# A change to a kernel

A Trainium2 kernel in Tile for eight cores. Each change is traced through the code before it is run; then its result is given, and at the end why.

## The inputs

From the reference program:

~~~python
D_MODEL = 2048
BATCH = 1
SEQ = 512
DEPTH = 1
D_MIX = D_MODEL
CHUNK = 128
SGU_GROUPS = 8
SGU_DIM = (D_MIX // 2) // SGU_GROUPS
SGU_WIDTH = SGU_GROUPS * SGU_DIM
HEAD_DIM = 64
N_Q_HEADS = (D_MIX // 2) // HEAD_DIM
N_KV_HEADS = 2
WINDOW = 128
ATTN_WIDTH = N_Q_HEADS * HEAD_DIM
KV_WIDTH = N_KV_HEADS * HEAD_DIM
IN_WIDTH = 2 * SGU_WIDTH + ATTN_WIDTH + 2 * KV_WIDTH
PEER_HEADS = 8
N_KEYS = 128
N_EXPERTS = N_KEYS * N_KEYS
PEER_TOPK = 16
D_QUERY = 256
EXPERT_BLOCK = 128
EPS = 1e-6
kernel_name = "hybrid_gmlp_swa_sink_peer_block"
_first_inputs = setup_float32
_narrow_inputs = setup_float32
_drawn_inputs = setup_float32
def setup_float32(seed: int = 0) -> dict:
    key = jax.random.key(0)
    ks = jax.random.split(key, 16)
    L = DEPTH
    def nrm(k, shape, scale):
        return jax.random.normal(k, shape, jnp.float32) * scale
    return {
        "x": nrm(ks[0], (BATCH, SEQ, D_MODEL), 1.0),
        "norm1_g": 1.0 + nrm(ks[1], (L, D_MODEL), 0.01),
        "w_in": nrm(ks[2], (L, D_MODEL, IN_WIDTH), D_MODEL ** -0.5),
        "sgu_ln_g": 1.0 + nrm(ks[3], (L, SGU_GROUPS, SGU_DIM), 0.01),
        "sgu_ln_b": nrm(ks[4], (L, SGU_GROUPS, SGU_DIM), 0.01),
        "w_spatial": nrm(ks[5], (L, SGU_GROUPS, CHUNK, CHUNK), CHUNK ** -0.5),
        "b_spatial": 1.0 + nrm(ks[6], (L, SGU_GROUPS, CHUNK), 0.01),
        "attn_sinks": nrm(ks[7], (L, N_Q_HEADS), 0.5),
        "w_out": nrm(ks[8], (L, D_MIX, D_MODEL), D_MIX ** -0.5),
        "norm2_g": 1.0 + nrm(ks[9], (L, D_MODEL), 0.01),
        "w_query": nrm(ks[10], (L, D_MODEL, PEER_HEADS * D_QUERY), D_MODEL ** -0.5),
        "sub_keys": nrm(ks[11], (L, 2, N_KEYS, D_QUERY // 2), (D_QUERY // 2) ** -0.5),
        "expert_down": nrm(ks[12], (L, N_EXPERTS, D_MODEL), D_MODEL ** -0.5),
        "expert_up": nrm(ks[13], (L, N_EXPERTS, D_MODEL), PEER_HEADS ** -0.5),
        "norm_f_g": 1.0 + nrm(ks[14], (D_MODEL,), 0.01),
    }
def setup_float32(seed=0):
    import zlib
    import numpy as np
    out = dict(_first_inputs(seed))
    spreads = {}
    factors = {}
    for name, (base, spread) in spreads.items():
        noise = np.random.default_rng([zlib.crc32(name.encode()), seed]).standard_normal(out[name].shape)
        drawn = base * np.exp(spread * noise) if base else spread * noise
        out[name] = __import__('jax').numpy.asarray(drawn.astype(out[name].dtype))
    for name, factor in factors.items():
        out[name] = (out[name] * factor).astype(out[name].dtype)
    return out
def setup_float32(seed=0):
    out = dict(_narrow_inputs(seed))
    wider = {'norm1_g': 4.32,
     'sgu_ln_g': 7.29,
     'sgu_ln_b': 7.58,
     'b_spatial': 5.83,
     'attn_sinks': 11.51,
     'norm2_g': 3.79,
     'norm_f_g': 6.27}
    for name, times in wider.items():
        mean = out[name].mean()
        out[name] = (mean + times * (out[name] - mean)).astype(out[name].dtype)
    return out
def setup_float32(seed=0):
    import zlib
    import numpy as np
    out = dict(_drawn_inputs(seed))
    spreads = {}
    factors = {}
    for name, (base, spread) in spreads.items():
        noise = np.random.default_rng([zlib.crc32(name.encode()), seed]).standard_normal(out[name].shape)
        drawn = base * np.exp(spread * noise) if base else spread * noise
        out[name] = __import__('jax').numpy.asarray(drawn.astype(out[name].dtype))
    for name, factor in factors.items():
        out[name] = (out[name] * factor).astype(out[name].dtype)
    return out
def setup_inputs():
    return {k: jnp.asarray(v).astype(jnp.bfloat16) for k, v in setup_float32(0).items()}
~~~

## The kernel

This version passes the check below. Parts that the changes do not touch are left out, as marked.

~~~python
from contextlib import ExitStack
import concourse.bass as bass
import concourse.tile as tile
from concourse import mybir
BF = mybir.dt.bfloat16
F32 = mybir.dt.float32
U32 = mybir.dt.uint32
ALU = mybir.AluOpType
ACTF = mybir.ActivationFunctionType
AX = mybir.AxisListType
ALL = ("core_a", "core_b", "hbm")
GROUPS = [list(range(8))]
EPS = 1e-6
NEG = -1e30
MARK = -3e38
ON_PE = (0, 1)
def input_shard_spec():
    return {
        "sgu_ln_g": (None, ALL, None),
        "sgu_ln_b": (None, ALL, None),
        "w_spatial": (None, ALL, None, None),
        "b_spatial": (None, ALL, None),
# ... lines 23 to 29 left out
def kernel(tc, ins, outs):
# ... lines 31 to 40 left out
    with es:
# ... lines 42 to 44 left out
        P = es.enter_context(tc.sbuf_pool(name="persist", bufs=1))
        PS = es.enter_context(tc.psum_pool(name="ps", bufs=1))
        def pg(shape=(128, 512), dt=F32, name="pg"):
            return PS.tile(list(shape), dt, name=name, tag="g", bufs=4)
        def pt(shape=(128, 1024), dt=BF, name="pt"):
            return PS.tile(list(shape), dt, name=name, tag="t", bufs=2)
        def pd(shape=(128, 1024), dt=BF, name="pd"):
            return PS.tile(list(shape), dt, name=name, tag="d", bufs=2)
        ident = P.tile([128, 128], BF, name="ident")
        blk1 = P.tile([128, 128], BF, name="blk1")
        half = P.tile([128, 1], F32, name="half")
        dT = [P.tile([128, 16, 128], BF, name=f"dT{i}") for i in range(16)]
        h2T = P.tile([128, 2, 8, 2, 256], BF, name="h2T")
        x2 = P.tile([128, 4, 256], BF, name="x2")
        gf = P.tile([128, 256], BF, name="gf")
        skT = P.tile([128, 2, 128], BF, name="skT")
        qTr = P.tile([128, 2, 512], BF, name="qTr")
        rbc2 = P.tile([128, 512], BF, name="rbc2")
        xt = P.tile([128, 4, 256], BF, name="xt")
        xr = P.tile([128, 2, 512], BF, name="xr")
        p1 = ExitStack()
        A = p1.enter_context(tc.sbuf_pool(name="p1", bufs=1))
        gsm = A.tile([16, 128], BF, name="gsm")
        wsp = A.tile([128, 128], BF, name="wsp")
        g2s = A.tile([1, 256], BF, name="g2s")
        bsp = A.tile([1, 128], BF, name="bsp")
        snk = A.tile([128, 2], BF, name="snk")
        lng = A.tile([128, 2, 128], BF, name="lng")
        sk = A.tile([128, 2, 128], BF, name="sk")
        wo = A.tile([128, 16, 256], BF, name="wo")
        xo = A.tile([128, 4, 256], BF, name="xo")
        wq = A.tile([128, 16, 256], BF, name="wq")
        dns = []
        def load_dn():
            i = len(dns)
            if 3 <= i < 5:
                dn = dflat[i + 11]
            else:
                dn = P.tile([128, 2048], BF, name="dn", tag="dn", bufs=3)[:]
            src = down_d[128 * i:128 * (i + 1), :]
            if i in ON_PE:
                nc.sync.dma_start(out=dn, in_=src)
            else:
                for e in range(4):
                    nc.sync.dma_start(out=dn[:, 512 * e:512 * (e + 1)],
                                      in_=src[32 * e:32 * (e + 1)].rearrange("a (g c) -> g a c", g=4))
            dns.append(dn)
        def dp_pe(i, hf):
            tp = pt(name="dp")
            v = dns[i].rearrange("e (p k) -> e k p", k=16)
            for k in range(8):
                nc.tensor.transpose(tp[:, 128 * k:128 * (k + 1)], v[:, 8 * hf + k], ident[:])
            return i, hf, tp
        def dp_ev(st, eng="a"):
            i, hf, tp = st
            dst = dT[i][:, 8 * hf:8 * hf + 8, :].rearrange("p k e -> p (k e)")
            if eng == "a":
                nc.scalar.copy(dst, tp[:])
            else:
                nc.vector.tensor_copy(dst, tp[:])
        def dpv(i, hf):
            v = dns[i].rearrange("p (e b k) -> p k e b", e=4, k=16)
            nc.vector.transpose(dT[i][:, 8 * hf:8 * hf + 8, :].rearrange("p k (e a) -> p k e a", e=4),
                                v[:, 8 * hf:8 * hf + 8])
        onef = A.tile([128, 128], F32, name="onef")
        oneb = A.tile([128, 128], BF, name="oneb")
        identf = A.tile([128, 128], F32, name="identf")
        mask = A.tile([128, 2, 256], BF, name="mask")
        kz = [A.tile([128, 512], BF, name=f"kz{h}") for h in range(2)]
        io_p = A.tile([128, 128], mybir.dt.int32, name="io_p")
        io_f = A.tile([128, 128], F32, name="io_f")
        g1T = A.tile([128, 16], F32, name="g1T")
        ss = A.tile([128, 4], F32, name="ss")
        rstd = A.tile([128, 4], F32, name="rstd")
        dg = A.tile([128, 4, 128], BF, name="dg")
        rbc1 = A.tile([128, 512], F32, name="rbc1")
        g2T = A.tile([128, 2], F32, name="g2T")
        wspT = A.tile([128, 128], BF, name="wspT")
        snf = A.tile([128, 2], F32, name="snf")
        vk = A.tile([128, 4, 192], BF, name="vk")
        vg = A.tile([128, 4, 128], BF, name="vg")
        qT = A.tile([128, 512], BF, name="qT")
        ut = A.tile([128, 512], BF, name="ut")
        uT = A.tile([128, 512], BF, name="uT")
        mx = A.tile([128, 2, 2, 2], F32, name="mx")
        nmx = A.tile([128, 2, 2, 2], F32, name="nmx")
        esk = A.tile([128, 2, 2, 2], F32, name="esk")
        den = A.tile([128, 2, 2, 2], F32, name="den")
        bst = A.tile([128, 4, 6], F32, name="bst")
        mv = A.tile([128, 4, 2], F32, name="mv")
        rs = A.tile([128, 4], F32, name="rs")
        vn = A.tile([128, 4, 128], BF, name="vn")
        aT = A.tile([128, 512], BF, name="aT")
        at = A.tile([128, 512], BF, name="at")
        gT = A.tile([128, 1], F32, name="gT")
        Cb = A.tile([128, 128], F32, name="Cb")
        rstd8 = A.tile([128, 4], F32, name="rstd8")
        nrstd8 = A.tile([128, 4], F32, name="nrstd8")
# ... lines 143 to 148 left out
        xT = A0.tile([128, 16, 512], BF, name="xT")
        w_v = w_in.rearrange("(k p) c -> p k c", p=128)
        nc.scalar.dma_start(out=gsm[:], in_=ins["norm1_g"][0].rearrange("(k p) -> k p", p=128))
        def load_x(T):
            nc.sync.dma_start(out=xs[T], in_=x[128 * T:128 * (T + 1), :])
        def load_w(c, part):
            ks = slice(4 * c, 4 * c + 4)
            for o, n, src in (((256, 128, pid * 128 + 2048), (384, 64, (pid // 4) * 64 + 3072), (448, 64, (pid // 4) * 64 + 3200)),
                              ((0, 128, pid * 128), (128, 128, pid * 128 + 1024)))[part]:
                nc.sync.dma_start(out=wi[c][:, :, o:o + n], in_=w_v[:, ks, bass.ds(src, n)])
        load_x(0)
        load_x(1)
        load_w(0, 0)
        load_w(1, 0)
        load_x(2)
        load_x(3)
        load_w(0, 1)
        load_w(2, 0)
        load_w(3, 0)
        for c in (1, 2, 3):
            load_w(c, 1)
        nc.sync.dma_start(out=lng[:, 0, :], in_=ins["sgu_ln_g"][0].to_broadcast([128, 128]))
        nc.sync.dma_start(out=lng[:, 1, :], in_=ins["sgu_ln_b"][0].to_broadcast([128, 128]))
        nc.sync.dma_start(out=sk[:], in_=ins["sub_keys"][0].rearrange("s k d -> k s d"))
        nc.sync.dma_start(out=wo[:], in_=w_out.rearrange("(k p) n -> p k n", p=128))
        nc.sync.dma_start(out=xo[:], in_=x[:, bass.ds(pid * 256, 256)].rearrange("(t p) n -> p t n", p=128))
        load_dn()
        nc.sync.dma_start(out=wq[:], in_=wq_d.rearrange("(p k) c -> p k c", k=16))
        def load_more():
            after(bT[0:1, 256:264])
            load_dn()
            after(aT[0:1, 256:264])
            load_dn()
            after(h2l[0][0:1, 1, 0:8])
            load_dn()
            after(h2l[1][0:1, 1, 0:8])
            for _ in range(4):
                load_dn()
        zero = A.tile([128, 512], BF, name="zero")
        nc.vector.memset(zero[:], 0.0)
        nc.gpsimd.memset(ident[:], 1.0)
        nc.gpsimd.affine_select(out=ident[:], in_=ident[:], compare_op=ALU.is_equal, fill=0.0,
                                base=0, pattern=[[-1, 128]], channel_multiplier=1)
        nc.gpsimd.dma_start(out=wsp[:], in_=ins["w_spatial"][0, 0])
        nc.gpsimd.dma_start(out=g2s[:], in_=ins["norm2_g"][:])
        nc.gpsimd.dma_start(out=bsp[:], in_=ins["b_spatial"][0])
        nc.gpsimd.dma_start(out=snk[:], in_=ins["attn_sinks"][:].to_broadcast([128, 2]))
        nc.gpsimd.memset(onef[:], 1.0)
        nc.gpsimd.memset(half[:], -0.5)
        nc.gpsimd.memset(oneb[:], 1.0)
        nc.gpsimd.affine_select(out=identf[:], in_=onef[:], compare_op=ALU.is_equal, fill=0.0,
                                base=0, pattern=[[-1, 128]], channel_multiplier=1)
        nc.gpsimd.memset(mask[:], 0.0)
        nc.gpsimd.memset(mask[:, 0, 0:128], NEG)
        nc.gpsimd.affine_select(out=mask[:, 1, 0:128], in_=mask[:, 1, 0:128], compare_op=ALU.is_ge, fill=NEG,
                                base=-1, pattern=[[1, 128]], channel_multiplier=-1)
# ... lines 205 to 213 left out
        def rsqrt(dst, src, scale):
            nc.gpsimd.tensor_scalar(out=dst, in0=src, scalar1=scale, scalar2=EPS, op0=ALU.mult, op1=ALU.add)
            nc.gpsimd.tensor_tensor(out=dst, in0=dst, in1=half[:, 0:1].to_broadcast([128, dst.shape[-1]]), op=ALU.pow)
        def keep_warm(n, warm=None):
            if warm is None:
                warm = pd((128, 512), F32, name="warm")
            for _ in range(n):
                nc.tensor.matmul(warm[:], zero[:, 0:128], zero[:], start=True, stop=True)
        keep_warm(10)
        smp = pt(name="smp")
        nc.tensor.transpose(smp[:, 0:16], gsm[:], ident[0:16, 0:16])
        nc.vector.tensor_copy(g1T[:], smp[:, 0:16])
        aTf = [A0.tile([128, 8, 256], BF, name=f"aTf{p}") for p in range(2)]
        bTf = [A0.tile([128, 8, 256], BF, name=f"bTf{p}") for p in range(2)]
        sq8 = [A0.tile([8, 256], BF, name=f"sq8{p}") for p in range(2)]
# ... lines 229 to 231 left out
        bT = A0.tile([128, 512], BF, name="bT")
        scr = A0.tile([1, 8], BF, name="scr")
        def after(ap):
            nc.sync.dma_start(out=scr[:], in_=ap)
        def xpose(T):
            for hf in range(2):
                tp = pt() if hf == 0 else pd()
                for k in range(8):
                    kk = hf * 8 + k
                    nc.tensor.transpose(tp[:, 128 * k:128 * (k + 1)], xs[T][:, 128 * kk:128 * (kk + 1)], ident[:])
                dst = xT[:, hf * 8:hf * 8 + 8, 128 * T:128 * (T + 1)]
                src = tp[:].rearrange("p (k t) -> p k t", k=8)
                if hf == 0:
                    nc.vector.tensor_copy(dst, src)
                else:
                    nc.scalar.copy(dst, src)
        def sumsq(T, c0=0):
            nc.scalar.activation(out=junk[:, c0:], in_=xs[T][:, c0:], func=ACTF.Square, accum_out=ss[:, T:T + 1])
        def gain(c, part, eng=nc.vector):
            for k in range(4):
                w = wi[c][:, k, 0:256] if part else wi[c][:, k, 256:512]
                eng.tensor_scalar(out=w, in0=w, scalar1=g1T[:, 4 * c + k:4 * c + k + 1], scalar2=1.0, op0=ALU.mult, op1=ALU.mult)
        za = [pg((128, 2, 256), name=f"za{p}") for p in range(2)]
        zb = [pg((128, 2, 256), name=f"zb{p}") for p in range(2)]
        def proj(c, p, part):
            cs = slice(256 * p, 256 * p + 256)
            acc = (za, zb)[part][p]
            for k in range(4):
                kk = 4 * c + k
                w = wi[c][:, k, :]
                nc.tensor.matmul(acc[:, 0, :], w[:, 0:128] if part else w[:, 256:384], xT[:, kk, cs],
                                 start=(kk == 0), stop=False)
                for b in range(2):
                    T = 2 * p + b
                    nc.tensor.matmul(acc[:, 1, 128 * b:128 * b + 128], xT[:, kk, 128 * T:128 * (T + 1)],
                                     w[:, 128:256] if part else w[:, 384:512], start=False, stop=(kk == 15 and b == 1))
        def rstds(p):
            h = slice(2 * p, 2 * p + 2)
            rsqrt(rstd[:, h], ss[:, h], 1.0 / 2048)
            nc.gpsimd.tensor_scalar(out=rstd8[:, h], in0=rstd[:, h], scalar1=0.125, scalar2=0.0, op0=ALU.mult, op1=ALU.add)
            nc.gpsimd.tensor_scalar(out=nrstd8[:, h], in0=rstd[:, h], scalar1=-0.125, scalar2=0.0, op0=ALU.mult, op1=ALU.add)
        def rstd_row():
            for T in range(4):
                nc.vector.tensor_scalar(out=dg[:, T, :], in0=ident[:], scalar1=rstd[:, T:T + 1], scalar2=None, op0=ALU.mult)
            rbp = pt((128, 512), F32, name="rbp")
            nc.tensor.matmul(rbp[:], oneb[:], dg[:].rearrange("p a b -> p (a b)"), start=True, stop=True)
            nc.scalar.copy(rbc1[:], rbp[:])
        dum = A.tile([128, 1], F32, name="dum")
        xpose(0)
# ... lines 281 to 284 left out
        gain(0, 0)
        proj(0, 0, 0)
        gain(1, 0)
        proj(1, 0, 0)
        xpose(2)
        xpose(3)
        gain(0, 1, nc.gpsimd)
        sumsq(2)
        sumsq(3)
        nc.scalar.activation(out=dum[:], in_=half[:], func=ACTF.Exp)
        rstds(1)
        for c in (1, 2, 3):
            gain(c, 1, nc.gpsimd)
        proj(0, 1, 0)
        proj(1, 1, 0)
        gain(2, 0)
        proj(2, 0, 0)
        proj(2, 1, 0)
        gain(3, 0)
        proj(3, 0, 0)
        proj(3, 1, 0)
        def params():
            nc.vector.tensor_copy(g2T[:], smq[:, 0:4:2])
            nc.vector.tensor_copy(gT[:], smq[:, 4:5])
            nc.vector.tensor_copy(wspT[:], smq[:, 128:256])
            nc.vector.tensor_copy(skT[:].rearrange("p a b -> p (a b)"), smq[:, 256:512])
        def z_keys(p):
            for b in range(2):
                T = 2 * p + b
                nc.vector.tensor_scalar(out=vk[:, T, 64:192].rearrange("p (r c) -> p r c", r=2),
                                        in0=za[p][:, 1, 128 * b:128 * b + 64].unsqueeze(1).to_broadcast([128, 2, 64]),
                                        scalar1=rstd[:, T:T + 1], scalar2=None, op0=ALU.mult)
        def z_query(p):
            cs = slice(256 * p, 256 * p + 256)
            nc.scalar.copy(qT[:, cs], za[p][:, 0, :])
        def z_values(p):
            for b in range(2):
                T = 2 * p + b
                nc.scalar.activation(out=vk[:, T, 0:64], in_=za[p][:, 1, 128 * b + 64:128 * b + 128], func=ACTF.Copy,
                                     scale=rstd[:, T:T + 1])
        def z_ut(p):
            cs = slice(256 * p, 256 * p + 256)
            nc.vector.tensor_tensor(out=ut[:, cs], in0=zb[p][:, 0, :], in1=rbc1[:, cs], op=ALU.mult)
        def z_gelu(p):
            cs = slice(256 * p, 256 * p + 256)
            for b in range(2):
                T = 2 * p + b
                nc.scalar.activation(out=vg[:, T, :], in_=zb[p][:, 1, 128 * b:128 * b + 128], func=ACTF.Gelu,
                                     scale=rstd[:, T:T + 1])
            nc.scalar.activation(out=uT[:, cs], in_=ut[:, cs], func=ACTF.Gelu)
        def ln_stats(p):
            for T in (2 * p, 2 * p + 1):
                nc.vector.bn_stats(out=bst[:, T, :], in_=vg[:, T, :])
                nc.vector.bn_aggr(out=mv[:, T, :], in_=bst[:, T, :])
            rsqrt(rs[:, 2 * p:2 * p + 2], mv[:, 2 * p:2 * p + 2, 1], 1.0)
        def ln_apply(p):
            for T in (2 * p, 2 * p + 1):
                nc.vector.tensor_scalar(out=vn[:, T, :], in0=vg[:, T, :], scalar1=mv[:, T, 0:1], scalar2=rs[:, T:T + 1],
                                        op0=ALU.subtract, op1=ALU.mult)
        def keys(p):
            cs = slice(256 * p, 256 * p + 256)
            tk = pt((128, 256), name="tk")
            for b in range(2):
                nc.tensor.transpose(tk[:, 128 * b:128 * (b + 1)], vk[:, 2 * p + b, 64:192], ident[:])
            nc.vector.tensor_copy(kz[0][0:64, cs], tk[0:64, :])
            nc.vector.tensor_copy(kz[1][64:128, cs], tk[64:128, :])
        scs = {}
        def scores(p):
            for h in range(2):
                sc = scs[p, h] = (pg if p else pd)((128, 2, 256), F32, name="sc")
                mk = mask[:] if p == 0 else mask[:, 1, :].unsqueeze(1).to_broadcast([128, 2, 256])
                nc.tensor.matmul(sc[:], ident[:], mk, start=True, stop=False)
                for b in range(2):
                    T = 2 * p + b
                    lo = 128 if T == 0 else 0
                    nc.tensor.matmul(sc[:, b, lo:256], qT[:, 128 * T:128 * (T + 1)],
                                     kz[h][:, 128 * T - 128 + lo:128 * T + 128], start=False, stop=(b == 1))
        def maxes(p):
            for h in range(2):
                nc.vector.tensor_reduce(out=mx[:, p, h, :], in_=scs[p, h][:], axis=AX.X, op=ALU.max)
            for b in range(2):
                T = 2 * p + b
                nc.vector.scalar_tensor_tensor(out=nmx[:, p, :, b], in0=mx[:, p, :, b], scalar=nrstd8[:, T:T + 1],
                                               in1=snf[:], op0=ALU.mult, op1=ALU.min)
            nc.vector.tensor_tensor(out=esk[:, p], in0=nmx[:, p], in1=snf[:].unsqueeze(2).to_broadcast([128, 2, 2]),
                                    op=ALU.subtract)
        pb = [A.tile([128, 2, 2, 256], BF, name=f"pb{p}") for p in range(2)]
        def exps(p):
            for h in range(2):
                for b in range(2):
                    T = 2 * p + b
                    nc.scalar.activation(out=pb[p][:, h, b, :], in_=scs[p, h][:, b, :], func=ACTF.Exp,
                                         scale=rstd8[:, T:T + 1], bias=nmx[:, p, h, b:b + 1],
                                         accum_out=den[:, p, h, b:b + 1])
                if h == 0:
                    nc.scalar.activation(out=esk[:, p], in_=esk[:, p], func=ACTF.Exp)
        sps = {}
        def gated_mix(p):
            sp = sps[p] = pt((128, 256), F32, name="sp")
            for b in range(2):
                nc.tensor.matmul(sp[:, 128 * b:128 * (b + 1)], vn[:, 2 * p + b, :], wspT[:], start=(b == 0), stop=(b == 1))
        def gated_out(p):
            cs = slice(256 * p, 256 * p + 256)
            nc.vector.scalar_tensor_tensor(out=at[:, cs].rearrange("p (b t) -> p b t", b=2),
                                           in0=sps[p][:].rearrange("p (b t) -> p b t", b=2), scalar=gT[:],
                                           in1=Cb[:].unsqueeze(1).to_broadcast([128, 2, 128]), op0=ALU.mult, op1=ALU.add)
        def gated_mul(p):
            cs = slice(256 * p, 256 * p + 256)
            nc.vector.tensor_tensor(out=aT[:, cs], in0=at[:, cs], in1=uT[:, cs], op=ALU.mult)
        def gated_send(p):
            ia = cc.remote_dma_broadcast_einops(aTf[p][:], aT[:, 256 * p:256 * p + 256], remote_sem=cc.sems[p],
                                                repeat="R p x -> S p R x")
            cc.wait_inc(cc.sems[p], ia, acquire=[aTf[p][:]])
        tpps, pTs, obs = {}, {}, {}
        def norm_add(p, h):
            nc.vector.tensor_tensor(out=den[:, p, h], in0=den[:, p, h], in1=esk[:, p, h], op=ALU.add)
        def norm_rec(p, h):
            nc.vector.reciprocal(den[:, p, h], den[:, p, h])
        def att_norm(p, h):
            if h == 0:
                tpps[p] = pt((128, 2, 2, 2, 128), name="tpp")
            for b in range(2):
                nc.vector.tensor_scalar(out=pb[p][:, h, b, :], in0=pb[p][:, h, b, :], scalar1=den[:, p, h, b:b + 1],
                                        scalar2=None, op0=ALU.mult)
                for s in range(2):
                    nc.tensor.transpose(tpps[p][:, h, b, s, :], pb[p][:, h, b, 128 * s:128 * (s + 1)], ident[:])
        def att_evac(p, h):
            pT = pTs[p, h] = A.tile([128, 2, 2, 128], BF, name="pT", tag="pT", bufs=4)
            if h == 1:
                nc.scalar.copy(pT[:], tpps[p][:, h])
            else:
                nc.vector.tensor_copy(pT[:], tpps[p][:, h])
        def att_out(p, h):
            if h == 0:
                obs[p] = pt((128, 256), F32, name="ob")
            for b in range(2):
                T = 2 * p + b
                ss_ = [1] if T == 0 else [0, 1]
                for s in ss_:
                    nc.tensor.matmul(obs[p][64 * h:64 * h + 64, 128 * b:128 * (b + 1)], vk[:, T - 1 + s, 0:64],
                                     pTs[p, h][:, b, s, :], start=(s == ss_[0]), stop=(s == 1))
        def att_send(p):
            cs = slice(256 * p, 256 * (p + 1))
            nc.vector.tensor_copy(bT[:, cs], obs[p][:])
            ib = cc.remote_dma_broadcast_einops(bTf[p][:], bT[:, cs], remote_sem=cc.sems[2 + p], repeat="R p x -> S p R x")
            cc.wait_inc(cc.sems[2 + p], ib, acquire=[bTf[p][:]])
        h2l = [A0.tile([128, 2, 256], BF, name=f"h2l{p}") for p in range(2)]
        x2q = [A0.tile([128, 2, 256], BF, name=f"x2q{p}") for p in range(2)]
        ssr = [A0.tile([1, 256], BF, name=f"ssr{p}") for p in range(2)]
        xps = []
        def x_start(p, warm=0):
            xps.append([(pg if p else pd)((128, 256), F32, name="xp") for _ in range(2)])
            for _ in range(warm):
                for d in range(2):
                    nc.tensor.matmul(xps[p][d][:], zero[:, 0:128], zero[:, 0:256], start=True, stop=True)
            for d in range(2):
                for b in range(2):
                    nc.tensor.matmul(xps[p][d][:, 128 * b:128 * (b + 1)], xo[:, 2 * p + b, d:256:2], ident[:],
                                     start=(b == 0), stop=False)
        def x_part(p, z, d, last=False):
            for k in range(8):
                nc.tensor.matmul(xps[p][d][:], wo[:, 8 * z + k, d:256:2], (aTf, bTf)[z][p][:, k, :],
                                 start=False, stop=(last and k == 7))
        def x_evac(p):
            cs = slice(256 * p, 256 * (p + 1))
            nc.vector.tensor_scalar(out=h2l[p][:, 0, :], in0=xps[p][0][:], scalar1=g2T[:, 0:1], scalar2=None, op0=ALU.mult)
            nc.scalar.activation(out=h2l[p][:, 1, :], in_=xps[p][1][:], func=ACTF.Copy, scale=g2T[:, 1:2])
            ih = cc.remote_dma_broadcast_einops(h2T[:, p].rearrange("p c d x -> p (c d x)"),
                                                h2l[p][:].rearrange("p d x -> p (d x)"),
                                                remote_sem=cc.sems[4 + p], repeat="R (i c) x -> S (R i) (c x)",
                                                sizes=dict(i=16, c=8))
            cc.wait_inc(cc.sems[4 + p], ih, acquire=[h2T[:, p]])
            for d in range(2):
                nc.scalar.activation(out=x2q[p][:, d, :], in_=xps[p][d][:], func=ACTF.Square)
            for d in range(2):
                nc.scalar.copy(xr[:, d, cs], xps[p][d][:])
        def x_sq(p):
            ssp = pt((1, 256), F32, name="ssp")
            for d in range(2):
                nc.tensor.matmul(ssp[:], oneb[:, 0:1], x2q[p][:, d, :], start=(d == 0), stop=(d == 1))
            nc.vector.tensor_copy(ssr[p][:], ssp[:])
            isq = cc.remote_dma_broadcast_einops(sq8[p][:], ssr[p][:], remote_sem=cc.sems[6 + p], repeat="R p x -> S (R p) x")
            cc.wait_inc(cc.sems[6 + p], isq, acquire=[sq8[p][:]])
        def x_trans(T):
            xtp = pt((128, 256), name="xtp")
            for d in range(2):
                nc.tensor.transpose(xtp[:, 128 * d:128 * (d + 1)], xr[:, d, 128 * T:128 * (T + 1)], ident[:])
            nc.scalar.copy(xt[:, T, :].rearrange("p (m d) -> p d m", d=2), xtp[:].rearrange("p (d m) -> p d m", d=2))
        qps = []
        def q_part(p, k0, k1):
            if k0 == 0:
                qps.append(pg((128, 2, 256), name="qp"))
            for kk in range(k0, k1):
                for s in range(2):
                    nc.tensor.matmul(qps[p][:, s, :], wq[:, kk, 128 * s:128 * (s + 1)], h2T[:, p, kk // 2, kk % 2, :],
                                     start=(kk == 0 and s == 0), stop=(kk == 15 and s == 1))
        r2c = [A0.tile([128, 2], F32, name=f"r2c{p}") for p in range(2)]
        dg2 = [A0.tile([128, 2, 128], BF, name=f"dg2{p}") for p in range(2)]
        epsa = A0.tile([128, 1], F32, name="epsa")
        nc.gpsimd.memset(epsa[:], EPS)
        def r2_col(p):
            r2p = pt((128, 2), F32, name="r2p")
            for b in range(2):
                nc.tensor.matmul(r2p[:, b:b + 1], sq8[p][:, 128 * b:128 * (b + 1)], oneb[0:8, 0:1], start=True, stop=True)
            nc.scalar.activation(out=r2c[p][:], in_=r2p[:], func=ACTF.Sqrt, scale=1.0 / 2048, bias=epsa[:])
            nc.vector.reciprocal(r2c[p][:], r2c[p][:])
            for b in range(2):
                nc.vector.tensor_scalar(out=dg2[p][:, b, :], in0=ident[:], scalar1=r2c[p][:, b:b + 1], scalar2=None, op0=ALU.mult)
        def r2_row(p):
            rb2 = pt((128, 256), F32, name="rb2")
            nc.tensor.matmul(rb2[:], oneb[:], dg2[p][:].rearrange("p a b -> p (a b)"), start=True, stop=True)
            nc.scalar.copy(rbc2[:, 256 * p:256 * p + 256], rb2[:])
        def q_evac(p):
            cs = slice(256 * p, 256 * p + 256)
            nc.vector.tensor_tensor(out=qTr[:, :, cs], in0=qps[p][:], in1=rbc2[:, cs].unsqueeze(1).to_broadcast([128, 2, 256]),
                                    op=ALU.mult)
        def h2_scale(p, c0=0, c1=8):
            for c in range(c0, c1):
                nc.vector.tensor_tensor(out=h2T[:, p, c], in0=h2T[:, p, c], op=ALU.mult,
                                        in1=rbc2[:, 256 * p:256 * p + 256].unsqueeze(1).to_broadcast([128, 2, 256]))
        nc.vector.tensor_scalar(out=snf[:], in0=snk[:], scalar1=-1.0, scalar2=None, op0=ALU.mult)
        z_keys(0)
        z_query(0)
        z_values(0)
        keys(0)
        z_keys(1)
        z_query(1)
        z_values(1)
        proj(0, 0, 1)
        keys(1)
        scores(0)
        maxes(0)
        exps(0)
        proj(0, 1, 1)
        scores(1)
        maxes(1)
        exps(1)
        for h in range(2):
            norm_add(0, h)
        for h in range(2):
            norm_rec(0, h)
        proj(1, 0, 1)
        proj(1, 1, 1)
        proj(2, 0, 1)
        att_norm(0, 0)
        att_norm(0, 1)
        proj(3, 0, 1)
        att_evac(0, 0)
        att_evac(0, 1)
        nc.scalar.activation(out=dum[:], in_=half[:], func=ACTF.Gelu)
        rstd_row()
        att_out(0, 0)
        att_out(0, 1)
        proj(2, 1, 1)
        for h in range(2):
            norm_add(1, h)
        for h in range(2):
            norm_rec(1, h)
        att_send(0)
        att_norm(1, 0)
        att_norm(1, 1)
        z_ut(0)
        z_gelu(0)
        smq = pt(name="smq")
        for d in range(2):
            nc.tensor.transpose(smq[:, 2 * d:2 * d + 1], g2s[:].rearrange("o (p d) -> o d p", d=2)[:, d], ident[0:1, 0:1])
        nc.tensor.transpose(smq[:, 4:5], lng[0:1, 0, :], ident[0:1, 0:1])
        nc.tensor.transpose(smq[:, 128:256], wsp[:], ident[:])
        nc.tensor.transpose(smq[:, 256:384], sk[:, 0, :], ident[:])
        nc.tensor.transpose(smq[:, 384:512], sk[:, 1, :], ident[:])
        proj(3, 1, 1)
        att_evac(1, 0)
        att_evac(1, 1)
        att_out(1, 0)
        att_out(1, 1)
        ln_stats(0)
        att_send(1)
        z_ut(1)
        z_gelu(1)
        params()
        cps = pt((128, 128), F32, name="cps")
        nc.tensor.matmul(cps[:], lng[:, 1, :], wspT[:], start=True, stop=False)
        nc.tensor.matmul(cps[:], oneb[0:1, :], bsp[:], start=False, stop=True)
        x_start(0)
        d00 = dp_pe(0, 0)
        ln_apply(0)
        nc.vector.tensor_copy(Cb[:], cps[:])
        gated_mix(0)
        dp_ev(d00)
        ln_stats(1)
        gated_out(0)
        gated_mul(0)
        gated_send(0)
        x_part(0, 1, 0)
        x_part(0, 1, 1)
        ln_apply(1)
        gated_mix(1)
        gated_out(1)
        gated_mul(1)
        gated_send(1)
        x_start(1)
        x_part(1, 1, 0)
        x_part(0, 0, 0, True)
        x_part(0, 0, 1, True)
        x_evac(0)
        x_part(1, 1, 1)
        x_sq(0)
        d01 = dp_pe(0, 1)
        dp_ev(d01)
        nc.vector.tensor_scalar(out=io_p[:], in0=io_p[:], scalar1=15, scalar2=None, op0=ALU.bitwise_and)
        nc.vector.tensor_copy(io_f[:], io_p[:])
        nc.vector.tensor_scalar(out=blk1[:], in0=io_f[:], scalar1=0.0, scalar2=None, op0=ALU.is_equal)
        x_part(1, 0, 0, True)
        x_part(1, 0, 1, True)
        x_evac(1)
        load_more()
        d10 = dp_pe(1, 0)
        x_sq(1)
        dp_ev(d10)
        dpv(2, 0)
        d11 = dp_pe(1, 1)
        r2_col(0)
        dp_ev(d11)
        q_part(0, 0, 8)
        r2_row(0)
        dpv(2, 1)
        q_part(0, 8, 16)
        q_evac(0)
        r2_col(1)
        h2_scale(0)
        q_part(1, 0, 8)
        r2_row(1)
        dpv(3, 0)
        q_part(1, 8, 16)
        q_evac(1)
        dpv(3, 1)
        dpv(4, 0)
        dpv(4, 1)
        C1.close()
        order.close()
        nc.gpsimd.dma_start(out=gf[:], in_=gfl)
        p0.close()
        p1.close()
        B = es.enter_context(tc.sbuf_pool(name="p2", bufs=1))
        gat = B.tile([128, 4, 16, 128], BF, name="gat")
        io_j = B.tile([128, 128], F32, name="io_j")
        iota = B.tile([128, 128, 8], BF, name="iota")
        nc.gpsimd.iota(io_j[:], pattern=[[1, 128]], base=0, channel_multiplier=0, allow_small_or_imprecise_dtypes=True)
        nc.gpsimd.tensor_copy(iota[:], io_j[:].unsqueeze(2).to_broadcast([128, 128, 8]))
        io16_ = B.tile([128, 16], BF, name="io16")
        nc.gpsimd.tensor_copy(io16_[:], io_j[:, 0:16])
        io16 = io16_[:]
        rcv = [B.tile([16, 8, 48], BF, name=f"rcv{q}") for q in range(4)]
        Gr = [B.tile([128, 8, 16, 16], BF, name=f"Gr{q}") for q in range(4)]
        C2 = ExitStack()
        cc = C2.enter_context(tc.collective(replica_groups=GROUPS, sems=9,
                                            shared_outs=[x2[:]] + [t[:] for t in rcv] + [t[:] for t in Gr]))
        rc3s, IJWs, ohs, Gss = {}, {}, {}, {}
        def route_c(q):
            rc3 = rc3s[q] = B.tile([16, 3, 8, 16], BF, name="rc3", tag="rc3", bufs=2)
            nc.vector.tensor_copy(rc3[:], rcv[q][:].rearrange("t r (c k) -> t c r k", c=3))
        def route_p(*qs):
            for q in qs:
                ptr = pt((128, 3, 16), name="ptr")
                for c in range(3):
                    nc.tensor.transpose(ptr[:, c, :], rc3s[q][:, c].rearrange("t r k -> t (r k)"), ident[0:16, 0:16])
                IJW = IJWs[q] = B.tile([128, 3, 16], BF, name="IJW", tag="IJW", bufs=4)
                nc.scalar.copy(IJW[:], ptr[:])
        def route_o(q, tb):
            IJW = IJWs[q]
            oA = B.tile([128, 128, 8], BF, name="oA", tag="oA", bufs=2)
            oB = B.tile([128, 128, 8], BF, name="oB", tag="oB", bufs=2)
            ohs[q, tb] = oA, oB
            def bc(c):
                return IJW[:, c, 8 * tb:8 * tb + 8].unsqueeze(1).to_broadcast([128, 128, 8])
            nc.vector.tensor_tensor(out=oA[:], in0=iota[:], in1=bc(0), op=ALU.is_equal)
            nc.vector.tensor_tensor(out=oB[:], in0=iota[:], in1=bc(1), op=ALU.is_equal)
            nc.vector.tensor_tensor(out=oA[:], in0=oA[:], in1=bc(2), op=ALU.mult)
        def route_g(q, tb):
            if tb == 0:
                Gss[q] = B.tile([128, 8, 16, 16], BF, name="Gs", tag="Gs", bufs=2)
            Gs = Gss[q]
            oA, oB = ohs[q, tb]
            for t4 in range(2):
                gp = pt((128, 512), F32, name="gp")
                for u in range(4):
                    nc.tensor.matmul(gp[:, 128 * u:128 * (u + 1)], oB[:, :, 4 * t4 + u], oA[:, :, 4 * t4 + u],
                                     start=True, stop=True)
                t0 = 8 * tb + 4 * t4
                nc.scalar.copy(Gs[:, :, :, t0:t0 + 4].rearrange("p s i t -> p t (s i)"),
# ... lines 675 to 681 left out
        ssb = B.tile([128, 4, 256], F32, name="ssb")
        def route_s(*qs):
            for q in qs:
                rsp = pt((128, 256), F32, name="rsp")
                for s in range(2):
                    nc.tensor.matmul(rsp[:, 128 * s:128 * (s + 1)], qTr[:, s, 128 * q:128 * (q + 1)], skT[:, s, :],
                                     start=True, stop=True)
                nc.scalar.copy(ssb[:, q, :], rsp[:])
        def down_tile(i, dp, mid={}):
            for kk in range(16):
                if kk in mid:
                    mid[kk]()
                nc.tensor.matmul(dp[:], dT[i][:, kk, :], h2T[:, :, kk // 2, kk % 2, :], start=(kk == 0), stop=(kk == 15))
        dp0 = pg(name="dpm")
        down_tile(0, dp0, {4: lambda: route_s(0, 1), 12: lambda: route_s(2, 3)})
        h2_scale(1)
        nc.vector.tensor_tensor(out=dp0[:, 256:512], in0=dp0[:, 256:512], in1=rbc2[:, 256:512], op=ALU.mult)
        nc.scalar.activation(out=gat[:, :, 0, :], in_=dp0[:].rearrange("p (q t) -> p q t", q=4), func=ACTF.Gelu)
        def topk(q):
            v = B.tile([128, 2, 16], F32, name="v", tag="v", bufs=2)
            ix = B.tile([128, 2, 16], U32, name="ix", tag="ix", bufs=2)
            ixf = B.tile([128, 2, 16], BF, name="ixf", tag="ixf", bufs=2)
            for s in range(2):
                sv = ssb[:, q, 128 * s:128 * (s + 1)]
                wk = B.tile([128, 128], F32, name="wk", tag="wk", bufs=2)
# ... lines 707 to 718 left out
            cd = B.tile([128, 16, 16], F32, name="cd", tag="cd", bufs=2)
            cw = B.tile([128, 256], F32, name="cw", tag="cw", bufs=2)
# ... lines 721 to 723 left out
            tv = B.tile([128, 16], F32, name="tv", tag="tv", bufs=2)
            ti = B.tile([128, 16], U32, name="ti", tag="ti", bufs=2)
# ... lines 726 to 735 left out
            nm = B.tile([128, 1], F32, name="nm", tag="nm", bufs=2)
            zs = B.tile([128, 1], F32, name="zs", tag="zs", bufs=2)
            nc.vector.tensor_scalar(out=nm[:], in0=tv[:, 0:1], scalar1=-1.0, scalar2=None, op0=ALU.mult)
            yield
            nc.scalar.activation(out=tv[:], in_=tv[:], func=ACTF.Exp, bias=nm[:], accum_out=zs[:])
            ab = B.tile([128, 2, 16], U32, name="ab", tag="ab", bufs=2)
            abf = B.tile([128, 2, 16], BF, name="abf", tag="abf", bufs=2)
# ... lines 743 to 748 left out
            pk = B.tile([128, 3, 16], BF, name="pk", tag="pk", bufs=2)
            ef = B.tile([128, 2, 16], F32, name="ef", tag="ef", bufs=2)
            ohs_ = []
            for s in range(2):
                oh = B.tile([128, 16, 16], BF, name="oh", tag="oh", bufs=4)
# ... lines 754 to 756 left out
                nc.gpsimd.tensor_tensor(out=oh[:], in0=oh[:], in1=ixf[:, s, :].unsqueeze(1).to_broadcast([128, 16, 16]),
                                        op=ALU.mult)
            yield
            yield
# ... lines 761 to 772 left out
        def zipped(*gens):
            gens = list(gens)
            while gens:
                gens = [g for g in gens if next(g, 1) is None]
        def expand(i):
            while len(dns) < min(16, i + 3):
                load_dn()
            dpv(i, 0)
            dpv(i, 1)
            load_up()
        up = [B.tile([128, 2048], BF, name=f"up{i}") for i in range(8)]
        up = [u[:] for u in up] + [dT[i][:].rearrange("p k e -> p (k e)") for i in range(8)]
        nup = [0]
        def load_up():
            i = nup[0]
            if i == 16:
                return
            nup[0] += 1
            nc.sync.dma_start(out=up[i], in_=up_d[128 * i:128 * (i + 1), :])
        def gate(q, i0, i1):
            gv = gat[:, q, i0:i1].rearrange("p i (r t) -> p i r t", r=8)
            nc.vector.tensor_tensor(out=gv, in0=gv, in1=Gr[q][:, :, i0:i1].rearrange("p r i t -> p i r t"), op=ALU.mult)
        def x_pair(a, b):
            x_trans(a)
            x_trans(b)
# ... lines 798 to 836 left out
        y2 = B.tile([128, 4, 256], BF, name="y2")
        epst = B.tile([128, 1], F32, name="epst")
        nc.gpsimd.memset(epst[:], EPS)
        def gemm_up(q, banks, ns, i0, i1):
            for i in range(i0, i1):
                for n in ns:
                    nc.tensor.matmul(banks[n][:], gat[:, q, i, :], up[i][:, 512 * n:512 * (n + 1)],
                                     start=(i == 0), stop=(i == 15))
# ... lines 845 to 859 left out
        def finish_tile(q, sb):
            fg = dT[12 + q][:].rearrange("p k e -> p (k e)")
            x3 = B.tile([128, 256], F32, name="x3", tag="x3", bufs=1)
            s3 = B.tile([128, 1], F32, name="s3", tag="s3", bufs=2)
            s3b = B.tile([128, 1], BF, name="s3b", tag="s3b", bufs=2)
            jk3 = B.tile([128, 256], BF, name="jk3", tag="jk3", bufs=1)
            fo = B.tile([128, 256], BF, name="fo", tag="fo", bufs=2)
# ... lines 867 to 879 left out
        def banks_for(q):
            return [pg(name="yb") if q % 2 == 0 else (pt if n % 2 == 0 else pd)((128, 512), F32, name="yb2")
                    for n in range(4)]
# ... lines 883 to 910 left out
~~~

## The check

Each version is built for the chip and then run in the instruction-level simulator with its race detector on. The run must end, and the outputs must be finite and agree with the reference within bounds. A version can fail by a data race, a semaphore race, a deadlock, NaN or inf, wrong values, a read of memory that it has not written, or a refusal by the build. The simulator fills memory that was never written with NaN and refuses most reads of bytes that still belong to an earlier tile. Tile gives a tile its slot at its first write; tiles of one tag take their slots in the order in which the code first writes them, while other ready work may be reordered; a deadlock over slots is found when the kernel is built.

## Change 1, to the kernel above

~~~diff
--- before.py
+++ after.py
@@ -174,16 +174,6 @@
         nc.sync.dma_start(out=xo[:], in_=x[:, bass.ds(pid * 256, 256)].rearrange("(t p) n -> p t n", p=128))
         load_dn()
         nc.sync.dma_start(out=wq[:], in_=wq_d.rearrange("(p k) c -> p k c", k=16))
-        def load_more():
-            after(bT[0:1, 256:264])
-            load_dn()
-            after(aT[0:1, 256:264])
-            load_dn()
-            after(h2l[0][0:1, 1, 0:8])
-            load_dn()
-            after(h2l[1][0:1, 1, 0:8])
-            for _ in range(4):
-                load_dn()
         zero = A.tile([128, 512], BF, name="zero")
         nc.vector.memset(zero[:], 0.0)
         nc.gpsimd.memset(ident[:], 1.0)
@@ -322,15 +312,13 @@
                 T = 2 * p + b
                 nc.scalar.activation(out=vk[:, T, 0:64], in_=za[p][:, 1, 128 * b + 64:128 * b + 128], func=ACTF.Copy,
                                      scale=rstd[:, T:T + 1])
-        def z_ut(p):
-            cs = slice(256 * p, 256 * p + 256)
-            nc.vector.tensor_tensor(out=ut[:, cs], in0=zb[p][:, 0, :], in1=rbc1[:, cs], op=ALU.mult)
         def z_gelu(p):
-            cs = slice(256 * p, 256 * p + 256)
             for b in range(2):
                 T = 2 * p + b
                 nc.scalar.activation(out=vg[:, T, :], in_=zb[p][:, 1, 128 * b:128 * b + 128], func=ACTF.Gelu,
                                      scale=rstd[:, T:T + 1])
+            cs = slice(256 * p, 256 * p + 256)
+            nc.vector.tensor_tensor(out=ut[:, cs], in0=zb[p][:, 0, :], in1=rbc1[:, cs], op=ALU.mult)
             nc.scalar.activation(out=uT[:, cs], in_=ut[:, cs], func=ACTF.Gelu)
         def ln_stats(p):
             for T in (2 * p, 2 * p + 1):
@@ -525,26 +513,6 @@
             norm_rec(0, h)
         proj(1, 0, 1)
         proj(1, 1, 1)
-        proj(2, 0, 1)
-        att_norm(0, 0)
-        att_norm(0, 1)
-        proj(3, 0, 1)
-        att_evac(0, 0)
-        att_evac(0, 1)
-        nc.scalar.activation(out=dum[:], in_=half[:], func=ACTF.Gelu)
-        rstd_row()
-        att_out(0, 0)
-        att_out(0, 1)
-        proj(2, 1, 1)
-        for h in range(2):
-            norm_add(1, h)
-        for h in range(2):
-            norm_rec(1, h)
-        att_send(0)
-        att_norm(1, 0)
-        att_norm(1, 1)
-        z_ut(0)
-        z_gelu(0)
         smq = pt(name="smq")
         for d in range(2):
             nc.tensor.transpose(smq[:, 2 * d:2 * d + 1], g2s[:].rearrange("o (p d) -> o d p", d=2)[:, d], ident[0:1, 0:1])
@@ -552,24 +520,42 @@
         nc.tensor.transpose(smq[:, 128:256], wsp[:], ident[:])
         nc.tensor.transpose(smq[:, 256:384], sk[:, 0, :], ident[:])
         nc.tensor.transpose(smq[:, 384:512], sk[:, 1, :], ident[:])
+        proj(2, 0, 1)
+        att_norm(0, 0)
+        att_norm(0, 1)
+        params()
+        proj(3, 0, 1)
+        att_evac(0, 0)
+        att_evac(0, 1)
+        nc.scalar.activation(out=dum[:], in_=half[:], func=ACTF.Gelu)
+        for h in range(2):
+            norm_add(1, h)
+        for h in range(2):
+            norm_rec(1, h)
+        att_out(0, 0)
+        att_out(0, 1)
+        proj(2, 1, 1)
+        att_send(0)
+        att_norm(1, 0)
+        att_norm(1, 1)
+        rstd_row()
+        cps = pt((128, 128), F32, name="cps")
+        nc.tensor.matmul(cps[:], lng[:, 1, :], wspT[:], start=True, stop=False)
+        nc.tensor.matmul(cps[:], oneb[0:1, :], bsp[:], start=False, stop=True)
         proj(3, 1, 1)
+        z_gelu(0)
         att_evac(1, 0)
         att_evac(1, 1)
         att_out(1, 0)
         att_out(1, 1)
         ln_stats(0)
+        nc.vector.tensor_copy(Cb[:], cps[:])
+        z_gelu(1)
         att_send(1)
-        z_ut(1)
-        z_gelu(1)
-        params()
-        cps = pt((128, 128), F32, name="cps")
-        nc.tensor.matmul(cps[:], lng[:, 1, :], wspT[:], start=True, stop=False)
-        nc.tensor.matmul(cps[:], oneb[0:1, :], bsp[:], start=False, stop=True)
         x_start(0)
+        ln_apply(0)
+        gated_mix(0)
         d00 = dp_pe(0, 0)
-        ln_apply(0)
-        nc.vector.tensor_copy(Cb[:], cps[:])
-        gated_mix(0)
         dp_ev(d00)
         ln_stats(1)
         gated_out(0)
@@ -577,49 +563,58 @@
         gated_send(0)
         x_part(0, 1, 0)
         x_part(0, 1, 1)
+        x_start(1)
         ln_apply(1)
         gated_mix(1)
         gated_out(1)
         gated_mul(1)
         gated_send(1)
-        x_start(1)
+        load_dn()
+        after(bT[0:1, 0:8])
+        load_dn()
+        after(bT[0:1, 256:264])
+        load_dn()
+        after(aT[0:1, 256:264])
+        load_dn()
+        d01 = dp_pe(0, 1)
+        dp_ev(d01)
+        dpv(2, 0)
         x_part(1, 1, 0)
         x_part(0, 0, 0, True)
         x_part(0, 0, 1, True)
         x_evac(0)
         x_part(1, 1, 1)
+        dpv(2, 1)
         x_sq(0)
-        d01 = dp_pe(0, 1)
-        dp_ev(d01)
+        x_part(1, 0, 0, True)
+        x_part(1, 0, 1, True)
+        x_evac(1)
+        after(h2l[1][0:1, 1, 0:8])
+        for _ in range(3):
+            load_dn()
+        dpv(3, 0)
+        d10 = dp_pe(1, 0)
+        x_sq(1)
+        dp_ev(d10)
         nc.vector.tensor_scalar(out=io_p[:], in0=io_p[:], scalar1=15, scalar2=None, op0=ALU.bitwise_and)
         nc.vector.tensor_copy(io_f[:], io_p[:])
         nc.vector.tensor_scalar(out=blk1[:], in0=io_f[:], scalar1=0.0, scalar2=None, op0=ALU.is_equal)
-        x_part(1, 0, 0, True)
-        x_part(1, 0, 1, True)
-        x_evac(1)
-        load_more()
-        d10 = dp_pe(1, 0)
-        x_sq(1)
-        dp_ev(d10)
-        dpv(2, 0)
+        dpv(3, 1)
         d11 = dp_pe(1, 1)
         r2_col(0)
         dp_ev(d11)
         q_part(0, 0, 8)
         r2_row(0)
-        dpv(2, 1)
+        dpv(4, 0)
         q_part(0, 8, 16)
         q_evac(0)
         r2_col(1)
         h2_scale(0)
         q_part(1, 0, 8)
         r2_row(1)
-        dpv(3, 0)
+        dpv(4, 1)
         q_part(1, 8, 16)
         q_evac(1)
-        dpv(3, 1)
-        dpv(4, 0)
-        dpv(4, 1)
         C1.close()
         order.close()
         nc.gpsimd.dma_start(out=gf[:], in_=gfl)
~~~

### Trace

1. Hunks in order.
 - `load_more` is deleted, with its seven `load_dn()` calls and four `after(...)` DMAs.
 - `z_ut` is folded into `z_gelu`: the `ut` multiply now sits between the two `vg` activations and the `uT` activation.
 - The block `proj(2, 0, 1)` to `z_gelu(0)` is removed and rewritten below the `smq` transposes. `smq` (tag "t") is now written before `tpp0`, `params()` moves up, and `rstd_row` (tag "t") moves behind `att_norm(1, *)`.
 - `cps` (tag "t") moves before `proj(3, 1, 1)`, and the `Cb` copy moves before `att_send(1)`.
 - `gated_mix(0)` now precedes `dp_pe(0, 0)`, and `x_start(1)` (tag "g") moves up.
 - The `load_dn`/`after` calls are inlined in two places, with a new `after(bT[0:1, 0:8])` and no `after(h2l[0]...)`.
 - `dp_pe(0, 1)` and the `dpv` calls move earlier. `x_part(1, 0, *)` and `x_evac(1)` move before the `io_p` lines.

2. Names. Is `load_more` or `z_ut` still called in a printed line? The one call of `load_more()` and both calls of `z_ut` are deleted too. Inside `z_gelu`, `cs` is defined before the `ut` line that uses it. Nothing printed dangles.

3. `z_gelu` data. `ut[:, cs]` reads `rbc1[:, cs]`, which is written by `nc.scalar.copy(rbc1[:], rbp[:])` in `rstd_row()`. `rstd_row()` is written after `att_norm(1, 1)`, and the first `z_gelu(0)` comes after `proj(3, 1, 1)`, so the writer is earlier. `zb[0]` is complete after `proj(3, 0, 1)` and `zb[1]` after `proj(3, 1, 1)`; both precede their readers. The multiply has one PSUM input (`zb`) and one SBUF input, so it respects the Trainium skill's PSUM page, which allows a VectorE instruction one PSUM tensor input. ScalarE and VectorE both read bank `zb[p]`; Tile serialises two engines on one bank of a tensor.

4. `params()` moved up. It reads `smq` columns 0, 2, 4 and 128 to 511. The transposes write columns 0 and 2 (from `g2s`), 4, 128:256, 256:384 and 384:512, all above it now. Their sources `g2s`, `lng`, `wsp` and `sk` are loaded near the top. Consumers come later: `wspT` in `cps`, `gT` in `gated_out`, `g2T` in `x_evac`. Every copied column has a writer.

5. Tag "t", two slots, in write order: tk0, tk1, smq, tpp0, obs0, tpp1, rbp, cps, obs1, sp0, dp00, sp1, dp01, ssp0, dp10, ssp1, dp11, r2p0, rb2_0, r2p1, rb2_1. The first trips:
 - smq takes tk0's slot; the `kz` copies are earlier.
 - tpp0 takes tk1's slot, likewise.
 - obs0 needs smq free: `params()` is earlier.
 - tpp1 needs tpp0 free: `att_evac(0, *)` is earlier.
 - rbp needs obs0 free: the `att_send(0)` copy is earlier.
 - cps needs tpp1 or rbp free. rbp's only reader, the `rbc1` copy, is earlier in the text, so a slot can come from there.

6. Correction and follow-up to step 5. With cps in rbp's slot, obs1 needs tpp1's, whose readers `att_evac(1, 0)` and `att_evac(1, 1)` stand before `att_out(1, 0)`. If cps instead waited on tpp1, could that wait close a cycle? `att_evac(1, 0)` on VectorE needs the tpp1 transposes and a `pT` slot (four buffers, four tiles in all). `att_evac(1, 1)` on ScalarE stands behind `z_gelu(0)`, which needs `rbc1`, `zb[0]` and `ut`. None of these needs cps, and the tpp1 transposes stand ahead of cps on the PE. So no cycle arises either way.

7. Rest of tag "t". sp0 needs cps free: `nc.vector.tensor_copy(Cb[:], cps[:])` is written earlier. dp00 needs obs1 free: the `att_send(1)` copy is earlier. sp1 needs sp0 (`gated_out(0)`) or dp00 (`dp_ev(d00)`); both are earlier. dp01 follows `dp_ev(d00)`, ssp0 follows `gated_out(1)`, dp10 follows `dp_ev(d01)`, ssp1 follows the `ssr` copy of ssp0, dp11 follows `dp_ev(d10)`. r2p0 needs ssp1 free, whose copy is in `x_sq(1)`. rb2_0 follows `dp_ev(d11)`. The chain runs to the end.

8. Tag "g", four slots: za0, za1, zb0, zb1, then sc(1,0), sc(1,1), xp(1,0), xp(1,1), qp0, qp1. The `x_start(1)` tiles need two slots. `exps(1)` frees the score tiles and `z_gelu(0)`, `z_gelu(1)` free `zb`, all written before. qp0 and qp1 use the remaining two. In tag "d", `x_start(0)` follows `exps(0)`. An earlier `x_start(1)` opens two accumulation groups, each in a tile with its own bank, and the later `x_part` matmuls use `start=False`. Other `start=True` matmuls go to other tiles, so by the skill's zero-region rule (one bank) they clear nothing here. This one rests on the tiles being live.

9. `load_dn` counts. i=0 is early. After `gated_send(1)` come i=1, 2, 3, 4; after `x_evac(1)` come i=5, 6, 7. That is eight in total, as before. i=3 and 4 go to `dflat[14]` and `dflat[15]`; the rest use tag "dn" with three slots: 0, 1, 2, then 5, 6, 7.
 - dn5 needs dn0 free: `dp_pe(0, 0)` and `dp_pe(0, 1)` are both earlier.
 - dn6 needs the slot of dn1 or dn2. `dpv(2, 0)` and `dpv(2, 1)`, the readers of dn2, are earlier than the load.
 - dn7 needs dn1 free: `dp_pe(1, 0)` and `dp_pe(1, 1)` come later in the text.
 
 Does the PE wait on anything behind dn7? `d10` needs dn1 (loaded) and a "t" slot; `d11` needs dp10 (`dp_ev(d10)`) or ssp1 (the `ssr` copy in `x_sq(1)`) free. VectorE's `dpv(3, *)` reads `dflat[14]`, loaded before. `x_sq(1)` needs `x2q[1]`. None needs dn7, so its wait ends.

10. Reads before loads. `dpv(2, 0)` reads `dns[2]`, appended by the third load above it; `dpv(3, *)` and `dpv(4, *)` read `dns[3]` and `dns[4]`; `d10` reads `dns[1]`. All list entries exist. i=1 and 2 use the partition layout that `dp_pe` and `dpv` expect through `ON_PE`, unchanged.

11. `dflat`, `xs` and `wi` are defined in lines left out, and may lie in `dT`. If so, the readers `xpose`, `sumsq`, `gain` and `proj` all stand before the first new write (`dp_ev(d00)`, then the loads into `dflat[14]`). Tile's tracking by tile then orders them. The deciding definition is not printed.

12. The `after` DMAs. `after(bT[0:1, 0:8])` reads what `att_send(0)` writes; `after(bT[0:1, 256:264])` follows `att_send(1)`; `after(aT[0:1, 256:264])` follows `gated_mul(1)`; `after(h2l[1]...)` follows `x_evac(1)`. All are 8 elements into `scr` [1, 8]. The removed `after(h2l[0])` guarded no data, only timing.

13. Collectives. The order of sends is still `att_send(0)`, `att_send(1)`, `gated_send(0)`, `gated_send(1)`, `x_evac(0)`, `x_sq(0)`, `x_evac(1)`, `x_sq(1)`, on sems 2, 3, 0, 1, 4, 6, 5, 7. Each semaphore has one send and one wait, as the text shows. `x_part` reads follow the matching `wait_inc`.

14. Smaller moves. `norm_add(1)`/`norm_rec(1)` follow `exps(1)` and precede `att_norm(1, *)`. `gated_out(0)` reads `Cb` after its copy. `ln_apply(0)` follows `ln_stats(0)`; `ln_stats(0)` follows `z_gelu(0)`, and `ln_stats(1)` follows `z_gelu(1)`. `blk1` has no printed reader before its line.

15. Weighing. The change reorders work without new operands or buffers. The riskiest new access is the first write of cps while tpp1 is unread; `nc.scalar.copy(rbc1[:], rbp[:])` and the independent `att_evac(1, *)` close it. Next comes dn7's wait, which the `d11` transposes end. Doubt remains only over the unprinted definitions. The forecast is that the version passes.

Verdict before the run: it passes the check (chance of passing: 90 in 100).

### Result

The version passed the check.

## Why change 1 passed

A near version read memory that it had not written, or went out of bounds:

~~~text
concourse.bass_interp.WorkerFailure: Worker process crashed during simulation: 1 (exit code 1), 2 (exit code 1), 3 (exit code 1), 4 (exit code 1), 5 (exit code 1), 6 (exit code 1), 7 (exit code 1), 8 (exit code 1)
Worker 1 raised RuntimeError: Attempt to read data for sbuf tensor h2l1_499 (id: 93) accessed memory that's uninitialized
(The other workers' errors are in this exception's `raised`, and on stderr.)
~~~

From that version to this one:

~~~diff
--- before.py
+++ after.py
@@ -577,7 +577,4 @@
         after(aT[0:1, 256:264])
         load_dn()
-        after(h2l[1][0:1, 1, 0:8])
-        for _ in range(3):
-            load_dn()
         d01 = dp_pe(0, 1)
         dp_ev(d01)
@@ -593,4 +590,7 @@
         x_part(1, 0, 1, True)
         x_evac(1)
+        after(h2l[1][0:1, 1, 0:8])
+        for _ in range(3):
+            load_dn()
         dpv(3, 0)
         d10 = dp_pe(1, 0)
~~~

The easiest break is the `after` probe on `h2l`. `after(ap)` issues `nc.sync.dma_start(out=scr[:], in_=ap)`, a real read of its argument. `h2l[1]` has no earlier writer in the printed code; it is first written in `x_evac(1)`, by `nc.vector.tensor_scalar(out=h2l[p][:, 0, :], ...)` and `nc.scalar.activation(out=h2l[p][:, 1, :], ...)`. The probe reads `h2l[1][0:1, 1, 0:8]`, the part the activation writes.

Tile derives dependencies from the accesses already traced, so a read written above its writer gets no wait on it. The near version had `after(h2l[1][0:1, 1, 0:8])` behind the `load_dn()` that follows `after(aT[0:1, 256:264])`, before `x_evac(1)`. Its message names the tensor: `h2l1_499`, "accessed memory that's uninitialized". The reading instruction is not named, but the lines that differ are the probe and three `load_dn()` calls, and of these only the probe reads `h2l[1]`; the version that differs only in their place passed.

Here the probe stands directly after `x_evac(1)`, so it waits for that write. The rule comes from the code's order, the check's statement on unwritten memory and the message. The other probes hold likewise: both `bT` reads follow `att_send(0)` and `att_send(1)`, and the `aT` read follows `gated_mul(1)`.

On a chip. No chip run of this version is shown, and a pass in the simulator leaves that open.

The trace in hindsight. The forecast was right. Step 12 decided it: it put `after(h2l[1]...)` behind `x_evac(1)`, although step 15 ranked `cps` and `dn7` as the riskier places. Two steps are inexact. Step 5 says "Tag "t", two slots, in write order: tk0, tk1, smq"; `smp = pt(name="smp")` is written before all of these, and so are the `pt()` tiles of `xpose`, so its list is not complete from the start. Step 15 says "The change reorders work without new operands or buffers"; the probe `after(bT[0:1, 0:8])`, which step 1 lists as new, adds a DMA with an operand that no earlier probe read. Step 11 rested on the unprinted `dflat`; this schedule passed, which settles that doubt for the simulator.

To carry over. When a probe DMA that only delays loads is moved, check that the bytes it reads have a writer above it in program order, because Tile makes it wait only for accesses already traced.
